# A change to a kernel

A Trainium2 kernel in raw Bass. Each change is traced through the code before it is run; then its result is given, and at the end why.

## The inputs

From the reference program:

~~~python
D_MODEL = 1024
BATCH = 1
SEQ = 512
DEPTH = 1
CHUNK = 64
Q_BLOCK = 128
SB_HEADS = 8
SB_HEAD_DIM = 64
SB_WIDTH = SB_HEADS * SB_HEAD_DIM
HG_HEADS = 4
HG_HEAD_DIM = 128
HG_WIDTH = HG_HEADS * HG_HEAD_DIM
N_BRANCH = 2
D_FF = 4 * D_MODEL
IN_COLS = 3 * SB_WIDTH + 4 * HG_WIDTH + N_BRANCH * D_MODEL
EPS = 1e-6
DEPTH_2 = 2
GRID_W = 64
CTX_LEN = 256
N_MIXERS = 2
N_A = (DEPTH_2 + 1) // 2
N_B = DEPTH_2 // 2
MLA_HEADS = 8
QK_NOPE = 128
QK_ROPE = 64
V_DIM = 128
QK_DIM = QK_NOPE + QK_ROPE
Q_LORA = 384
KV_LORA = 256
ROPE_THETA = 10000.0
GM_CHUNK = 128
GM_GROUPS = 8
GM_HALF = 2 * D_MODEL
GM_GROUP_DIM = GM_HALF // GM_GROUPS
FFN_HIDDEN = 4 * D_MODEL
N_MOD = 6
_drawn_inputs = setup_inputs
def setup_inputs(seed=0):
    out = dict(first_inputs(seed))
    for name, value in second_inputs(seed + 1).items():
        if name != "x":
            out[name + "_2"] = value
    return out
def setup_inputs(seed=0):
    import zlib
    import numpy as np
    out = dict(_drawn_inputs(seed))
    spreads = {}
    factors = {'b_gate': 6.064,
     'lb_logits': 2.766,
     'hg_norm_g': 3.349,
     'ctx_2': 4.913,
     'norm_mix_g_2': 3.259,
     'mla_q_a_norm_2': 8.0,
     'mla_kv_a_norm_2': 8.0,
     'mla_q_norm_2': 8.0,
     'mla_k_norm_2': 8.0,
     'gm_ln_g_2': 5.454,
     'gm_ln_b_2': 24.207,
     'gm_bs_2': 5.698,
     'norm_ffn_g_2': 4.561}
    for name, (base, spread) in spreads.items():
        noise = np.random.default_rng([zlib.crc32(name.encode()), seed]).standard_normal(out[name].shape)
        drawn = base * np.exp(spread * noise) if base else spread * noise
        out[name] = __import__('jax').numpy.asarray(drawn.astype(out[name].dtype))
    for name, factor in factors.items():
        out[name] = (out[name] * factor).astype(out[name].dtype)
    return out
~~~

## The kernel

This version passes the check below. Parts that the changes do not touch are left out, as marked.

~~~python
from contextlib import ExitStack
import concourse.bass as bass
from concourse import mybir
P = 128
T = 512
TC = 256
TK = T + TC
KT = 8
NC4 = T // P
SB_HEADS = 8
HG_HEADS = 4
MLA_HEADS = 8
EPS = 1e-6
D_MODEL = 1024
UNIT = 1024
W_SLOTS = 4
RAW_SLOTS = 4
CHUNK_UNITS = 2
HGRN_LEVELS = (64, 32, 16, 8, 4, 2, 1)
ADA_CHUNKS = 28
# ... lines 21 to 33 left out
FIRST = {}
_at = 0
for _name, _n in STREAM:
    FIRST[_name] = _at
# ... lines 38 to 48 left out
N_VECS = _at
# ... lines 50 to 54 left out
N_CONST_A = _at
# ... lines 56 to 59 left out
N_CONST_B = _at
def build_program(nc, weights, ada, x_t, ctx_t, vecs_in, const_a, const_b, ident_in, ws_t, bs_in, out):
    ctx = ExitStack()
    with ctx:
        KB = 1024
        a0 = (nc.sbuf_base + 31) // 32 * 32
        def at(name, off, cols, dt=F32):
            return nc.alloc_sbuf_tensor_at(name, [P, cols], dt, offset=a0 + off)
# ... lines 68 to 70 left out
        XH0, HH0, HL0, H0 = 64 * KB, 96 * KB, 112 * KB, 128 * KB
        M0 = 144 * KB
        x_hi = at("x_hi", XH0, KT * T, F32R)
        x_lo = at("x_lo", XH0 + 16 * KB, KT * T, F32R)
# ... lines 75 to 82 stand in the diff
        ones = at("ones", S0, P)
        ident = at("ident", S0 + 512, P)
        neg_ones = at("neg_ones", S0 + 1024, P)
        vecs = at("vecs", S0 + 1536, N_VECS)
        mods = at("mods", S0 + 1536 + 4 * N_VECS + 12, 4 * ADA_CHUNKS)
        derived = at("derived", S0 + 1536 + 4 * N_VECS + 12 + 448, 120)
        cst_a = at("cst_a", M0, N_CONST_A)
# ... lines 90 to 108 left out
        ada_w = at("ada_w", M0, 2 * 4096)
# ... lines 110 to 112 left out
        cst_b = at("cst_b", M0, N_CONST_B)
# ... lines 114 to 119 left out
        ctxx = at("ctxx", M0 + 36 * KB, KT * TC)
# ... lines 121 to 123 left out
        kpe_sq = at("kpe_sq", M0 + 32 * KB, TK)
        q_sq = at("q_sq", M0 + 36 * KB, 3 * T)
# ... lines 126 to 132 stand in the diff
        qr = at("qr", XH0 + 16 * KB, 4 * T)
        kr_a = at("kr_a", XH0 + 24 * KB, 2 * TK)
        kn = at("kn", HH0, MLA_HEADS * TK)
# ... lines 136 to 141 left out
        wst = at("wst", M0 + 32 * KB, KT * P)
        rs_b = at("rs_b", M0 + 36 * KB, KT * P)
        bs_b = at("bs_b", M0 + 40 * KB, KT * P)
        extra = at("extra", M0 + 44 * KB, 16 * P)
        g_u = at("g_u", M0 + 52 * KB, T)
# ... lines 147 to 159 stand in the diff
               "off_score", "off_kept", "ho_out", "ho_sq", "ho_total", "ho_log", "ho_scale", "ho_norm",
               "hg_sig", "hg_gate", "ho_high", "ho_low"]
# ... lines 162 to 171 left out
        sem = {n: ctx.enter_context(nc.semaphore(n)) for n in names}
        def v(name, j=0, n=1):
            o = VECS[name][0] + j
            return vecs[:, o:o + n]
        def tile(t, j, w=T):
            return t[:, j * w:(j + 1) * w]
        D_C, D_CC, D_LB, D_OLB, D_GAIN, D_RQ, D_AT = 0, 8, 16, 20, 24, 64, 96
        def dcol(o, n=1):
            return derived[:, o:o + n]
        def mod_col(layer, part, j):
            fb = part * KT + j
            chunk = fb // 4
            return (layer * 2 + chunk // 6) * 4 * ADA_PER_IT + (chunk % 6) * 4 + fb % 4
# ... lines 185 to 187 left out
        def mcol(c):
            return mods[:, c:c + 1]
# ... lines 190 to 194 left out
        def firsts(table):
            n, found = 0, {}
            for name, k in table:
                found[name] = n
                n += k
            found["end"] = n
# ... lines 201 to 227 stand in the diff
                for s in range(RAW_SLOTS):
                    sp.wait_ge(sem["w_ready"], r * 8 - 8 + 2 * s + 2)
                    load_chunk(r * RAW_SLOTS + s, s)
            for c in range(rounds * RAW_SLOTS, n_chunks):
                sp.wait_ge(sem["w_ready"], 2 * (c - RAW_SLOTS) + 2)
                load_chunk(c, c % RAW_SLOTS)
        @block.gpsimd
        def _(pool):
            def split_unit(u, k, first=False):
                if k % 2 == 0:
                    slot = k // 2
                    pool.wait_ge(sem["raw_in%d" % slot], (u - k) * 2 + 16)
                src = raw[:, k * UNIT:(k + 1) * UNIT]
# ... lines 241 to 257 left out
        def _(pe):
# ... lines 259 to 264 left out
            def group(dst, u, parts, first=True, last=True, new_unit=True, each=None, ready=None):
                if new_unit:
                    start_unit(u, ready)
                n = len(parts)
                for i, (j, hi, lo) in enumerate(parts):
                    if each is not None:
                        each(i)
                    m = pe.matmul(dst, w(w_hi, u, j), lo, start=first and i == 0, stop=False)
                    if new_unit and i == 0:
                        m.then_inc(sem["unit_started"], 1)
                    pe.matmul(dst, w(w_hi, u, j), hi, start=False, stop=False)
                    m = pe.matmul(dst, w(w_lo, u, j), hi, start=False, stop=last and i == n - 1)
                return m
            def a_bank(n):
                wait_pos(pe, "a_free", n - 3)
                return ps[:, n % 4, :]
            def d_bank(n):
                wait_pos(pe, "d_free", n - 1)
                return ps[:, 4 + n % 2, :]
            def x_parts(hi=x_hi, lo=x_lo, k=KT, w_=T, first_tile=0):
                return [(first_tile + j, tile(hi, j, w_), tile(lo, j, w_)) for j in range(k)]
            def stat(name, w_=T):
                i = NI[name]
# ... lines 288 to 298 stand in the diff
                    pe.wait_ge(sem["n_done"], NT[name] + i + 1)
                return each
# ... lines 301 to 326 left out
                                m.then_inc(sem["a_full"], 1)
            pe.wait_ge(sem["ones_set"], 2)
# ... lines 329 to 341 left out
                    pe.wait_ge(sem["a_free"], A["hg_f"])
# ... lines 343 to 375 left out
            def cst(name, j=0, n=P):
                if name == "neg_one":
# ... lines 378 to 383 stand in the diff
                    sb_scores(h + 1)
# ... lines 385 to 387 left out
            for j in range(4):
                group(a_bank(A["hg_f"] + j), FIRST["hg_f"] + j, x_parts()).then_inc(sem["a_full"], 1)
# ... lines 390 to 392 left out
            pe.wait_ge(sem["a_free"], A["merge"])
            pe.wait_ge(sem["d_free"], D["hg_g"])
# ... lines 395 to 402 left out
                        pe.wait_ge(sem["d_free"], D["hg_q"] + 4)
# ... lines 404 to 470 left out
            def feed_forward(name, norm, n_ff, with_ada):
                u0, a0_, d0_ = FIRST[name], A[name], D[name]
                with pe.Fori(0, 4) as it:
                    for j in range(8):
                        n = a0_ + it * 8 + j
                        pe.wait_ge(sem["a_free"], n - 3)
                        parts = x_parts()
                        group(ps[:, (a0_ + j) % 4, :], u0 + j, parts, ready=u0 + it * 16 + j,
                              each=norm_waits(norm) if j == 0 else None).then_inc(sem["a_full"], 1)
                    for j in range(8):
                        n = d0_ + it * 8 + j
                        pe.wait_ge(sem["d_free"], n - 1)
                        def hidden(i):
                            pe.wait_ge(sem["f_low"], it * 8 + n_ff * 32 + i + 1)
                        group(ps[:, 4 + (d0_ + j) % 2, :], u0 + 8 + j, x_parts(h_hi, h_lo),
                              ready=u0 + it * 16 + 8 + j, each=hidden if j == 0 else None)\
                            .then_inc(sem["d_full"], 1)
                    if with_ada:
                        pe.wait_ge(sem["ada_step"], it * 8 * ADA_PER_IT + 8 * ADA_PER_IT)
                        pe.wait_ge(sem["bank7_free"], it + 1)
                        for c in range(4 * ADA_PER_IT):
                            m = pe.matmul(ps[:, 7, c:c + 1], ada_acc[:, c * P:(c + 1) * P], ones[:, 0:1],
                                          start=True, stop=True)
                        m.then_inc(sem["ada_cols"], 1)
# ... lines 495 to 515 stand in the diff
                m = None
                for k in range(3):
                    t = 3 * b + k
                    u = FIRST["q_b"] + t // 8
                    if b == 0:
                        pe.wait_ge(sem["n_done"], NT["cq"] + k + 1)
# ... lines 522 to 527 stand in the diff
                        own = cst_b[:, CONSTS["half"][0] + hh:CONSTS["half"][0] + hh + 1]
# ... lines 529 to 548 left out
                        pe.wait_ge(sem["n_done"], NT["ck"] + 2)
                    group(dst, FIRST["k_b"] + h // 4, parts, new_unit=(h % 4 == 0 and half == 0))\
                        .then_inc(sem["a_full"], 1)
                pe.wait_ge(sem["a_free"], A["k_b"] + 2 * h + 2)
# ... lines 553 to 580 left out
                    m.then_inc(sem["a_full"], 1)
# ... lines 582 to 587 left out
                    pe.wait_ge(sem["a_free"], A["ff1"])
# ... lines 589 to 630 left out
            for j in range(KT):
                group(d_bank(D["mla_o"] + j), FIRST["mla_o"] + j, x_parts(o_hi, o_lo),
                      each=attended if j == 0 else None).then_inc(sem["d_full"], 1)
            pe.wait_ge(sem["o_low"], MLA_HEADS)
            stat("ffn0")
# ... lines 636 to 647 stand in the diff
                pe.wait_ge(sem["n_done"], NT["mix1"] + k + 1)
            token_major(FIRST["gm_v"], A["gm_v"], 4)
            for half in range(2):
                for j in range(8):
                    f = half * 8 + j
# ... lines 653 to 658 stand in the diff
                                      gv[:, c * 2048 + f * P:c * 2048 + (f + 1) * P],
                                      wst[:, (f // 2) * P:(f // 2 + 1) * P], start=True, stop=True)
                    m.then_inc(sem["d_full"], 1)
                def mixed(i, half=half):
                    pe.wait_ge(sem["gu_low"], half * 8 + i + 1)
# ... lines 664 to 673 stand in the diff
            xs = (lambda j: tile(x_hi, j), lambda j: tile(x_lo, j))
            gain = lambda n: (lambda j: dcol(D_GAIN + 8 * n + j))
# ... lines 676 to 683 stand in the diff
                       (lambda j: tile(cq_hi, j), lambda j: tile(cq_lo, j))),
                "ck": (lambda j: tile(ck_raw, j, TK), TK, 256, lambda j: v("kv_a_norm", j), None,
                       (lambda j: tile(ck_hi, j, TK), lambda j: tile(ck_lo, j, TK))),
                "ffn0": (main, T, 1024, gain(2), lambda j: mcol(mod_col(0, 3, j)), xs),
# ... lines 688 to 695 stand in the diff
            return ps[:, b:b + 2, :].rearrange("p b t -> p (b t)")
# ... lines 697 to 702 left out
        def _(act):
            def ordered(s, value):
                act.wait_ge(sem[s], value)
            def copy(out_, in_):
# ... lines 707 to 726 stand in the diff
                pieces = [(6, 0, min(w_, T))] + ([(7, T, w_)] if w_ > T else [])
                for bank, lo_, hi_ in pieces:
                    m = act.activation(n_r[:, lo_:hi_], ps[:, bank, 0:hi_ - lo_], ACT.Ln, bias=EPS,
# ... lines 730 to 738 stand in the diff
                    if shift is None:
                        m = copy(dst[0](j), t)
                    else:
                        m = act.activation(dst[0](j), t, ACT.Identity, bias=shift(j))
                    m.then_inc(sem["n_high"], 1)
            def a_tile(n):
                act.wait_ge(sem["a_full"], n + 1)
# ... lines 746 to 749 left out
            def copy_out(n, dst, scale=None):
# ... lines 751 to 753 left out
                else:
# ... lines 755 to 761 stand in the diff
                copy_out(A["sb_qk"] + 4 + j, tile(sb_k, j))
# ... lines 763 to 770 left out
                m.then_inc(sem["act_order"], 1)
                ordered("act_order", 2 * h + 1)
                act.activation(sb_e[:, :], sb_e[:, :], ACT.Exp, scale=-1.0).then_inc(sem["act_order"], 1)
# ... lines 774 to 797 left out
            act.activation(dcol(D_OLB, 4), dcol(D_LB, 4), ACT.Sigmoid, scale=-1.0).then_inc(sem["act_order"], 1)
# ... lines 799 to 805 left out
                act.activation(tile(hg_k, j), t, ACT.Sigmoid, scale=-1.0).then_inc(sem["a_free"], 1)
# ... lines 807 to 813 left out
                act.wait_ge(sem["d_free"], D["hg_q"] + j + 1)
# ... lines 815 to 835 left out
            act.dma_start(hres[:, :], x_t).then_inc(sem["x_loaded"], 16)
# ... lines 837 to 844 left out
                    act.wait_ge(sem["d_free"], D["hg_g"] + j - 1)
# ... lines 846 to 848 left out
            for j in range(KT):
                for g, name in enumerate(("gate_a", "gate_b")):
# ... lines 851 to 854 left out
                    if j >= 2:
                        act.wait_ge(sem["d_free"], D["merge"] + 2 * (j - 2) + g + 1)
                    act.activation(tile(m_t, (j % 2) * 2 + g), t, ACT.Sigmoid, bias=v(name, j))\
                        .then_inc(sem["a_free"], 1)
# ... lines 859 to 876 stand in the diff
                        act.activation(tile(f_r, j % 2), ps[:, (a0_ + j) % 4, :], ACT.Relu)\
                            .then_inc(sem["a_free"], 1)
                        act.wait_ge(sem["a_free"], n + a0_ + 1)
                        act.wait_ge(sem["d_full"], it * 8 + d0_)
                        act.activation(tile(h_hi, j), tile(f_r, j % 2), ACT.Square).then_inc(sem["f_high"], 1)
                    if with_ada:
# ... lines 883 to 896 stand in the diff
            for j in range(3):
                n = A["kv_a"] + 2 * j
# ... lines 899 to 908 stand in the diff
                t = a_tile(A["q_b"] + b)
# ... lines 910 to 918 left out
                act.activation(tile(q_sq, w_in), t, ACT.Square).then_inc(sem["a_free"], 1)
# ... lines 920 to 928 left out
                    act.activation(k_sq[:, lo_:hi_], t, ACT.Square).then_inc(sem["a_free"], 1)
# ... lines 930 to 934 left out
                    .then_inc(sem["act_order"], 1)
# ... lines 936 to 946 left out
            def at_exp(s):
# ... lines 948 to 952 left out
                act.activation(tile(at_p, s % 2, TK), ps_pair(b)[:, 0:TK], ACT.Exp,
                               bias=dcol(D_AT + 4 * (s % 2) + 1), scale=dcol(D_RQ + s),
                               accum_out=dcol(D_AT + 4 * (s % 2) + 2)).then_inc(sem["s_exp"], 1)
            def at_copy(s):
# ... lines 957 to 959 left out
                for half in range(2):
                    act.wait_ge(sem["t_full"], 2 * s + half + 1)
                    dst = at_pt[:, half * 3 * T:(half + 1) * 3 * T].rearrange("p (k t) -> p k t", k=3)
                    src = ps[:, 4 + half, 0:3 * P].rearrange("p (k t) -> p k t", k=3)
# ... lines 964 to 968 left out
            for s in range(4 * MLA_HEADS):
# ... lines 970 to 972 left out
                if s % 4 == 1 and s > 4:
# ... lines 974 to 984 stand in the diff
                    n = A["gm_v"] + cb * 4 + c
                    act.activation(gv[:, c * 2048 + cb * T:c * 2048 + (cb + 1) * T], a_tile(n), ACT.Gelu)\
                        .then_inc(sem["a_free"], 1)
# ... lines 988 to 990 left out
            act.activation(var, var, ACT.Ln, bias=EPS).then_inc(sem["gv_log"], 1)
            ordered("gv_log", 1)
            act.activation(var, var, ACT.Exp, scale=-0.5).then_inc(sem["gv_rstd"], 1)
            for half in range(2):
                for j in range(8):
                    f = half * 8 + j
                    t = a_tile(A["gm_u"] + f)
# ... lines 998 to 1001 left out
                    act.activation(g_u[:, :], t, ACT.Gelu).then_inc(sem["a_free"], 1)
                    act.wait_ge(sem["gu_mul"], f + 1)
# ... lines 1004 to 1010 stand in the diff
                act.dma_start(out[:, j * T:(j + 1) * T], tile(hres, j)).then_inc(sem["stored"], 16)
            act.wait_ge(sem["stored"], 16 * KT)
        @block.vector
        def _(dve):
            class Order:
                n = 0
            def ordered(ins):
# ... lines 1018 to 1043 stand in the diff
                    if j + 1 < k:
                        scaled(j + 1)
                    dve.wait_ge(sem["n_high"], NH[name] + j + 1)
                    high = dst[0](j).bitcast(F32)
                    if shift is None:
                        m = dve.tensor_tensor(dst[1](j), norm_t(name, j), high, ALU.subtract)
                    else:
# ... lines 1051 to 1056 stand in the diff
            dve.memset(ones[:, :], 1.0).then_inc(sem["ones_set"], 1)
            dve.memset(neg_ones[:, :], -1.0).then_inc(sem["ones_set"], 1)
# ... lines 1059 to 1065 stand in the diff
                    dve.wait_ge(sem["sp_decay"], h - 1)
                o = (h % 2) * 1280
# ... lines 1068 to 1098 left out
                dve.wait_ge(sem["a_free"], A["hg_f"] + j + 1)
# ... lines 1100 to 1104 left out
                    .then_inc(sem["d_free"], 1)
# ... lines 1106 to 1161 left out
                    .then_inc(sem["d_free"], 1)
                dve.wait_ge(sem["d_free"], D["hg_g"] + j + 1)
# ... lines 1164 to 1167 left out
            for j in range(KT):
                for g in range(2):
                    n = 2 * j + g
                    dve.wait_ge(sem["a_free"], A["merge"] + n + 1)
# ... lines 1172 to 1175 left out
                        .then_inc(sem["d_free"], 1)
                dve.wait_ge(sem["d_free"], D["merge"] + 2 * j + 2)
                dve.tensor_tensor(tile(m_t, 4), tile(m_t, 4), tile(m_t, 5), ALU.add).then_inc(sem["mg_sum"], 1)
# ... lines 1179 to 1181 left out
            def add_out(n, j, gate, bank=None):
                dve.wait_ge(sem["d_full"], n + 1)
# ... lines 1184 to 1196 stand in the diff
                        r, part = divmod(slot_no - 1, 2)
                        cvec = D_CC if r == 6 else D_C
                        acc = tile(ada_acc, r)
                        if part == 0:
                            dve.wait_ge(sem["ada_in%d" % (r % 2)], it * (64 if r % 2 == 0 else 48) + 16 * (r // 2) + 16)
                            if r == 0:
                                dve.wait_ge(sem["bank7_free"], it + 1)
# ... lines 1204 to 1213 left out
                            dve.sem_inc(sem["ada_used"], 1)
                    for j in range(8):
                        n = it * 8 + j
                        dve.wait_ge(sem["a_free"], n + a0_ + 1)
# ... lines 1218 to 1220 left out
                        dve.wait_ge(sem["f_high"], n + n_ff * 32 + 1)
# ... lines 1222 to 1224 left out
                    for j in range(8):
                        dve.wait_ge(sem["d_full"], it * 8 + d0_ + j + 1)
# ... lines 1227 to 1237 stand in the diff
                                              ("ffn0", lambda j: mod_col(0, 4, j)), ("mix1", lambda j: mod_col(1, 1, j)),
                                              ("ffn1", lambda j: mod_col(1, 4, j)))):
# ... lines 1240 to 1257 stand in the diff
                if pr:
# ... lines 1259 to 1261 left out
                dve.tensor_tensor(tile(qr, pr), tile(qr, pr), q_tmp[:, :], ALU.add).then_inc(sem["qb_rope"], 1)
# ... lines 1263 to 1298 left out
                    o_low_of(s // 4 - 1)
# ... lines 1300 to 1312 stand in the diff
                dve.scalar_tensor_tensor(extra[:, f * P:(f + 1) * P], rs_b[:, g * P:(g + 1) * P], v("ln_b", f),
                                         bs_b[:, g * P:(g + 1) * P], ALU.mult, ALU.add)\
                    .then_inc(sem["gm_extra"], 1)
            dve.wait_ge(sem["a_free"], A["gm_u"])
# ... lines 1317 to 1330 left out
            for half in range(2):
                for j in range(8):
# ... lines 1333 to 1336 left out
                    src = ps[:, 4 + n % 2, :].rearrange("p (c t) -> p c t", c=NC4)
# ... lines 1338 to 1340 left out
                                             ALU.mult, ALU.add).then_inc(sem["d_free"], 1)
                    dve.wait_ge(sem["d_free"], n + 1)
                    dve.wait_ge(sem["a_free"], A["gm_u"] + f + 1)
# ... lines 1344 to 1346 left out
                    dve.tensor_tensor(g_s[:, :], g_t[:, :], g_u[:, :], ALU.mult).then_inc(sem["gu_mul"], 1)
                    dve.wait_ge(sem["gu_high"], f + 1)
                    dve.tensor_tensor(tile(h_lo, j), g_s[:, :], tile(h_hi, j).bitcast(F32), ALU.subtract)\
# ... lines 1350 to 1357 stand in the diff
def _pack(tiles):
# ... lines 1359 to 1416 left out
    chunks, bias = [], []
    for it in range(4):
# ... lines 1419 to 1453 left out
        for half in (0, 32):
# ... lines 1455 to 1465 left out
    half = np.stack([np.arange(P) < 64, np.arange(P) >= 64], 1)
    b = np.concatenate([rot, np.cos(ang), np.sin(ang), half], 1).astype(np.float32)
    return np.ascontiguousarray(a), np.ascontiguousarray(b), np.eye(P, dtype=np.float32)
def _arrays(inputs):
    import numpy as np
    ada, ada_bias = _ada(inputs)
    ca, cb, ident = _constants()
# ... lines 1473 to 1493 left out
~~~

## The check

Each version is built for the chip and then run in the instruction-level simulator with its race detector on. The run must end, and the outputs must be finite and agree with the reference within bounds. A version can fail by a data race, a semaphore race, a deadlock, NaN or inf, wrong values, a read of memory that it has not written, or a refusal by the build. The simulator fills memory that was never written with NaN and refuses most reads of bytes that still belong to an earlier tile. The race detector takes semaphore waits and drains, with what follows from them, as order. Queue order serves between TensorE's matmuls and transposes, except in the row-tile case below; on another engine it does not order a compute instruction's write after an earlier compute instruction's read, whatever the distance. It also counts as data races, when nothing orders them, two engines on one PSUM bank and 32-partition quadrant, reads included; two matmuls from different row tiles of one tiling mode into one bank and quadrant; and two Pool instructions in which different Q7 cores both read or both write the same 16 partitions, the cores being counted from each operand's start partition. A wait on an engine's compute instruction covers its earlier compute instructions. Most reads of SBUF or PSUM bytes last written under another tensor's name are refused, padding included.

## Change 1, to the kernel above

~~~diff
--- before.py
+++ after.py
@@ -75,8 +75,13 @@
         h_hi = at("h_hi", HH0, KT * T, F32R)
         h_lo = at("h_lo", HL0, KT * T, F32R)
         hres = at("hres", H0, KT * T)
-        n_sq = at("n_sq", HL0, 2 * TK)
-        n_acc = at("n_acc", HL0 + 6 * KB, TK)
+        n_sq = at("n_sq", M0 + 54 * KB, 2 * T)
+        n_acc = at("n_acc", M0 + 58 * KB, T)
+        l_sq = at("l_sq", HL0, 2 * TK)
+        l_acc = at("l_acc", HL0 + 6 * KB, TK)
+        g_sq = at("g_sq", M0 + 46 * KB, 2 * T)
+        g_acc = at("g_acc", M0 + 50 * KB, T)
+        g_x = at("g_x", HL0, 2 * T)
         n_r = at("n_r", HL0 + 9 * KB, TK)
         n_t = at("n_t", HL0 + 12 * KB, 2 * T)
         S0 = M0 + 60 * KB
@@ -126,7 +131,7 @@
         q_rp = at("q_rp", M0 + 42 * KB, 2 * T)
         k_sq = at("k_sq", M0 + 46 * KB, TK)
         k_r = at("k_r", M0 + 49 * KB, TK)
-        q_tmp = at("q_tmp", HH0 + 24 * KB, T)
+        q_tmp = at("q_tmp", XH0 + 30 * KB, T)
         c_hi = at("c_hi", HH0, KT * TC, F32R)
         c_lo = at("c_lo", HH0 + 8 * KB, KT * TC, F32R)
         qn = at("qn", XH0, MLA_HEADS * T)
@@ -147,13 +152,14 @@
         g_t = at("g_t", M0 + 54 * KB, T)
         g_s = at("g_s", M0 + 56 * KB, T)
         g_st = at("g_st", M0 + 58 * KB, 64)
-        bs_row = at("bs_row", M0 + 52 * KB, KT * P)
+        bs_row = at("bs_row", M0, KT * P)
         ps = ctx.enter_context(nc.psum_tensor("ps", [P, 8, T], F32))
         names = (
-            ["raw_in%d" % i for i in range(RAW_SLOTS)]
+            ["raw_in%d" % i for i in range(RAW_SLOTS)] + ["x_in%d" % i for i in range(4)]
             + ["split_turn", "w_high", "w_ready", "unit_started", "a_full", "a_free", "d_full", "d_free"]
-            + ["x_loaded", "small_loaded", "ones_set", "act_order", "dve_order"]
+            + ["x_loaded", "vecs_loaded", "small_loaded", "ones_set", "act_order", "dve_order"]
             + ["n_squared", "n_added", "n_total", "n_log", "n_scale", "n_scaled", "n_high", "n_done"]
+            + ["g_squared", "g_added", "g_inverse", "g_sum", "g_log", "g_scale", "final_done"]
             + ["sp_scores", "sp_log", "sp_soft", "sp_decay", "sp_weights", "sp_out", "sp_high", "sp_low"]
             + ["hp_zero", "lb_diff", "lb_ready", "silu_c", "silu_done", "hf_sig", "hf_f", "hf_k", "hf_qs", "hf_log", "hf_b"]
             + ["lv_diff", "lv_exp", "lv_pair", "lv_score", "lv_kept", "off_diff", "off_exp", "ho_ready",
@@ -201,27 +207,31 @@
             return found
         A = firsts(A_TILES)
         D = firsts(D_TILES)
-        NORMS = [("norm1", 8), ("norm2", 8), ("final", 8), ("mix0", 8), ("ctx", 8), ("cq", 3), ("ck", 2),
+        NORMS = [("norm1", 8), ("norm2", 8), ("final", 8), ("ctx", 8), ("cq", 3), ("ck", 2),
                  ("ffn0", 8), ("mix1", 8), ("ffn1", 8)]
         NSQ = firsts([(n, k - 1) for n, k in NORMS])
         NT = firsts(NORMS)
         NI = {n: i for i, (n, _) in enumerate(NORMS)}
+        def squares_at(name):
+            return (l_sq, l_acc) if name in ("cq", "ck") else (n_sq, n_acc)
         def wait_pos(eng, s, value):
             if not isinstance(value, int) or value > 0:
                 eng.wait_ge(sem[s], value)
         block = ctx.enter_context(nc.Block())
         @block.sync
         def _(sp):
-            sp.dma_start(hres[:, :], x_t).then_inc(sem["x_loaded"], 16)
+            for i in range(4):
+                sp.dma_start(hres[:, 2 * i * T:2 * (i + 1) * T], x_t[:, 2 * i * T:2 * (i + 1) * T])\
+                    .then_inc(sem["x_in%d" % i], 16)
             def load_chunk(c, slot):
                 sp.dma_start(raw[:, slot * 2 * UNIT:(slot + 1) * 2 * UNIT], weights[c, :, :])\
                     .then_inc(sem["raw_in%d" % slot], 16)
-            load_chunk(0, 0)
-            sp.dma_start(vecs[:, :], vecs_in).then_inc(sem["small_loaded"], 16)
-            sp.dma_start(ident[:, :], ident_in).then_inc(sem["small_loaded"], 16)
-            sp.dma_start(cst_a[:, :], const_a).then_inc(sem["small_loaded"], 16)
-            for c in range(1, RAW_SLOTS):
+            sp.dma_start(vecs[:, :], vecs_in).then_inc(sem["vecs_loaded"], 16)
+            for c in range(RAW_SLOTS):
                 load_chunk(c, c)
+                if c == 1:
+                    sp.dma_start(ident[:, :], ident_in).then_inc(sem["small_loaded"], 16)
+                    sp.dma_start(cst_a[:, :], const_a).then_inc(sem["small_loaded"], 16)
             n_chunks = (N_UNITS + 1) // CHUNK_UNITS
             rounds = n_chunks // RAW_SLOTS
             with sp.Fori(1, rounds) as r:
@@ -288,11 +298,14 @@
                 pe.wait_ge(sem["n_added"], NSQ[name] + dict(NORMS)[name] - 1)
                 if i:
                     pe.wait_ge(sem["n_scale"], i)
+                acc = squares_at(name)[1]
+                m = pe.matmul(ps[:, 6, 0:min(w_, T)], ones[:, :], acc[:, 0:min(w_, T)], start=True, stop=True)
                 if w_ > T:
-                    pe.matmul(ps[:, 6, :], ones[:, :], n_acc[:, 0:T], start=True, stop=True)
-                    m = pe.matmul(ps[:, 7, 0:w_ - T], ones[:, :], n_acc[:, T:w_], start=True, stop=True)
-                else:
-                    m = pe.matmul(ps[:, 6, 0:w_], ones[:, :], n_acc[:, 0:w_], start=True, stop=True)
+                    m = pe.matmul(ps[:, 7, 0:w_ - T], ones[:, :], acc[:, T:w_], start=True, stop=True)
+                if name == "final":
+                    pe.wait_ge(sem["bank7_free"], 5)
+                    pe.wait_ge(sem["g_added"], KT - 1)
+                    m = pe.matmul(ps[:, 7, :], ones[:, :], g_acc[:, :], start=True, stop=True)
                 m.then_inc(sem["n_total"], 1)
             def norm_waits(name):
                 def each(i):
@@ -378,6 +391,7 @@
                     return neg_ones[:, :]
                 o = CONSTS[name][0] + j
                 return cst_a[:, o:o + n]
+            pe.wait_ge(sem["small_loaded"], 32)
             sb_scores(0)
             for h in range(SB_HEADS):
                 if h + 1 < SB_HEADS:
@@ -495,21 +509,20 @@
             stat("norm2")
             feed_forward("ff0", "norm2", 0, True)
             stat("final")
-            stat("mix0")
+            for j in range(3):
+                group(a_bank(A["q_a"] + j), FIRST["q_a"] + j, x_parts(), each=norm_waits("final") if j == 0 else None)\
+                    .then_inc(sem["a_full"], 1)
             stat("ctx", TC)
-            for j in range(3):
-                group(a_bank(A["q_a"] + j), FIRST["q_a"] + j, x_parts(), each=norm_waits("mix0") if j == 0 else None)\
-                    .then_inc(sem["a_full"], 1)
             for j in range(3):
                 n = A["kv_a"] + 2 * j
                 group(a_bank(n), FIRST["kv_a"] + j, x_parts()).then_inc(sem["a_full"], 1)
                 group(a_bank(n + 1)[:, 0:TC], FIRST["kv_a"] + j, x_parts(c_hi, c_lo, w_=TC), new_unit=False,
                       each=norm_waits("ctx") if j == 0 else None).then_inc(sem["a_full"], 1)
+                if j == 0:
+                    stat("cq")
             pe.wait_ge(sem["kpe_scaled"], 1)
             pe.wait_ge(sem["cstb_loaded"], 16)
             pe.matmul(ps[:, 4, :], cst_b[:, 0:P], kpe[:, TC:TK], start=True, stop=True).then_inc(sem["kpe_rot"], 1)
-            stat("cq")
-            stat("ck", TK)
             for b in range(12):
                 pr, w_in = b // 3, b % 3
                 dst = a_bank(A["q_b"] + b)
@@ -522,6 +535,8 @@
                     m = group(dst, u, [(t % 8, tile(cq_hi, k), tile(cq_lo, k))], first=k == 0, last=k == 2,
                               new_unit=t % 8 == 0)
                 m.then_inc(sem["a_full"], 1)
+                if b == 2:
+                    stat("ck", TK)
                 if w_in == 2:
                     pe.wait_ge(sem["a_free"], A["q_b"] + 3 * pr + 3)
                     for hh in range(2):
@@ -636,12 +651,12 @@
             feed_forward("ff1", "ffn0", 1, False)
             stat("mix1")
             pe.wait_ge(sem["gm_loaded"], 32)
+            pe.wait_ge(sem["d_free"], D["gm_u"])
             for i in range(2):
-                pe.wait_ge(sem["n_scale"], NI["mix1"] + 1)
-                pe.matmul(ps[:, 6 + i, :], ones[:, :], wst[:, i * T:(i + 1) * T], start=True, stop=True)\
+                pe.matmul(ps[:, 4 + i, :], ones[:, :], wst[:, i * T:(i + 1) * T], start=True, stop=True)\
                     .then_inc(sem["gm_rows"], 1)
+            pe.wait_ge(sem["n_scale"], NI["mix1"] + 1)
             for i in range(2):
-                pe.wait_ge(sem["gm_copy"], i + 1)
                 pe.matmul(ps[:, 6 + i, :], ones[0:1, :], bs_row[0:1, i * T:(i + 1) * T], start=True, stop=True)\
                     .then_inc(sem["gm_rows"], 1)
             for k in range(KT):
@@ -653,6 +668,7 @@
                     group(a_bank(A["gm_u"] + f), FIRST["gm_u"] + half * 16 + j, x_parts()).then_inc(sem["a_full"], 1)
                     dst = d_bank(D["gm_u"] + half * 16 + j)
                     if f == 0:
+                        pe.wait_ge(sem["gm_copy"], 4)
                         pe.wait_ge(sem["gv_norm"], 4)
                     for c in range(NC4):
                         m = pe.matmul(dst[:, c * P:(c + 1) * P],
@@ -664,10 +680,9 @@
                 for j in range(8):
                     group(d_bank(D["gm_u"] + half * 16 + 8 + j), FIRST["gm_u"] + half * 16 + 8 + j,
                           x_parts(h_hi, h_lo), each=mixed if j == 0 else None).then_inc(sem["d_full"], 1)
-            pe.wait_ge(sem["gm_copy"], 4)
             stat("ffn1")
             feed_forward("ff2", "ffn1", 2, False)
-        NH = firsts([(n, 0 if n == "final" else k) for n, k in NORMS])
+        NH = NT
         NK = dict(NORMS)
         def norm_spec(name):
             main = lambda j: tile(hres, j)
@@ -676,8 +691,7 @@
             return {
                 "norm1": (main, T, 1024, lambda j: v("norm1", j), None, xs),
                 "norm2": (main, T, 1024, lambda j: v("norm2", j), None, xs),
-                "final": (main, T, 1024, lambda j: v("final", j), None, None),
-                "mix0": (main, T, 1024, gain(0), lambda j: mcol(mod_col(0, 0, j)), xs),
+                "final": (main, T, 1024, gain(0), lambda j: mcol(mod_col(0, 0, j)), xs),
                 "ctx": (lambda j: tile(ctxx, j, TC), TC, 1024, gain(1), lambda j: mcol(ctx_col(0, j)),
                         (lambda j: tile(c_hi, j, TC), lambda j: tile(c_lo, j, TC))),
                 "cq": (lambda j: tile(cq_raw, j), T, 384, lambda j: v("q_a_norm", j), None,
@@ -688,8 +702,12 @@
                 "mix1": (main, T, 1024, gain(3), lambda j: mcol(mod_col(1, 0, j)), xs),
                 "ffn1": (main, T, 1024, gain(4), lambda j: mcol(mod_col(1, 3, j)), xs),
             }[name]
+        def square_of(name, j):
+            squares, w_ = squares_at(name)[0], norm_spec(name)[1]
+            step = TK if squares is l_sq else T
+            return squares[:, ((j - 1) % 2) * step:((j - 1) % 2) * step + w_]
         def norm_t(name, j):
-            return tile(n_sq, j % 2, TK) if name == "ck" else n_t[:, (j % 2) * T:(j % 2) * T + norm_spec(name)[1]]
+            return tile(l_sq, j % 2, TK) if name == "ck" else n_t[:, (j % 2) * T:(j % 2) * T + norm_spec(name)[1]]
         seg = [0, 512, 896, 1152]
         AX_X = mybir.AxisListType.X
         def ps_pair(b):
@@ -707,20 +725,37 @@
                 return act.activation(out_, in_, ACT.Copy)
             def exp_tables():
                 act.preload_act_table_set("natural_log_exp_and_others")
+            def load_ada(chunk, slot):
+                act.dma_start(tile(ada_w, slot, 4096), ada[bass.ds(chunk, 1), :, :].rearrange("a p n -> (a p) n"))\
+                    .then_inc(sem["ada_in%d" % slot], 16)
             def norm(name, ready):
                 src, w_, feats, _, shift, dst = norm_spec(name)
                 i, k = NI[name], NK[name]
+                squares, acc = squares_at(name)
                 for j in range(k):
                     ready(j)
                     if j == 0:
                         if i:
                             act.wait_ge(sem["n_total"], i)
-                        buf = n_acc[:, 0:w_]
+                        buf = acc[:, 0:w_]
                     else:
                         if j >= 3:
                             act.wait_ge(sem["n_added"], NSQ[name] + j - 2)
-                        buf = n_sq[:, ((j - 1) % 2) * TK:((j - 1) % 2) * TK + w_]
+                        buf = square_of(name, j)
                     act.activation(buf, src(j), ACT.Square).then_inc(sem["n_squared"], 1)
+                    if name == "final":
+                        if j >= 3:
+                            act.wait_ge(sem["g_added"], j - 2)
+                        act.activation(tile(g_sq, (j - 1) % 2) if j else g_acc[:, :], src(j), ACT.Square,
+                                       scale=v("final", j)).then_inc(sem["g_squared"], 1)
+                if name == "norm2":
+                    for chunk in range(2):
+                        load_ada(chunk, chunk)
+                if name == "final":
+                    act.wait_ge(sem["ada_used"], ADA_CHUNKS + 1)
+                    act.dma_start(cst_b[:, :], const_b).then_inc(sem["cstb_loaded"], 16)
+                    act.wait_ge(sem["ada_cols"], 4)
+                    act.dma_start(ctxx[:, :], ctx_t).then_inc(sem["ctx_loaded"], 16)
                 act.wait_ge(sem["n_total"], i + 1)
                 if i:
                     act.wait_ge(sem["n_done"], NT[name])
@@ -730,9 +765,17 @@
                                        scale=1.0 / feats)
                 m.then_inc(sem["n_log"], 1)
                 ordered("n_log", i + 1)
+                if name == "final":
+                    act.activation(g_x[:, 0:T], n_r[:, 0:w_], ACT.Exp, scale=-1.0).then_inc(sem["g_inverse"], 1)
+                    ordered("g_inverse", 1)
                 act.activation(n_r[:, 0:w_], n_r[:, 0:w_], ACT.Exp, scale=-0.5).then_inc(sem["n_scale"], 1)
-                if dst is None:
-                    return
+                if name == "final":
+                    act.wait_ge(sem["g_sum"], 1)
+                    act.activation(g_x[:, T:2 * T], g_x[:, 0:T], ACT.Ln, bias=EPS, scale=1.0 / feats)\
+                        .then_inc(sem["g_log"], 1)
+                    ordered("g_log", 1)
+                    act.activation(g_x[:, T:2 * T], g_x[:, T:2 * T], ACT.Exp, scale=-0.5)\
+                        .then_inc(sem["g_scale"], 1)
                 for j in range(k):
                     act.wait_ge(sem["n_scaled"], NH[name] + j + 1)
                     t = norm_t(name, j)
@@ -755,7 +798,7 @@
                     m = act.activation(dst, t, ACT.Copy, scale=scale)
                 m.then_inc(sem["a_free"], 1)
             exp_tables()
-            norm("norm1", lambda j: (act.wait_ge(sem["x_loaded"], 16), act.wait_ge(sem["small_loaded"], 48)))
+            norm("norm1", lambda j: act.wait_ge(sem["x_in%d" % (j // 2)], 16))
             for j in range(4):
                 copy_out(A["sb_qk"] + j, tile(sb_q, j), scale=0.125)
             for j in range(4):
@@ -859,18 +902,14 @@
                 act.wait_ge(sem["mg_sum"], j + 1)
                 copy(tile(m_hi, j), tile(m_t, 4)).then_inc(sem["mg_high"], 1)
             exp_tables()
-            def load_ada(chunk, slot):
-                act.dma_start(tile(ada_w, slot, 4096), ada[bass.ds(chunk, 1), :, :].rearrange("a p n -> (a p) n"))\
-                    .then_inc(sem["ada_in%d" % slot], 16)
             def feed_forward(name, n_ff, with_ada):
                 a0_, d0_ = A[name], D[name]
-                with act.Fori(0, 4) as it:
+                def groups(it, last):
                     for j in range(8):
-                        if with_ada:
-                            r = 0 if j == 0 else (j + 1) // 2 if j % 2 else None
-                            if r is not None:
-                                act.wait_ge(sem["ada_used"], it * 7 + max(r - 2, -1) + 2)
-                                load_ada(it * 7 + r, r % 2)
+                        if with_ada and j in (3, 5, 7):
+                            r = (j + 1) // 2
+                            act.wait_ge(sem["ada_used"], it * 7 + r)
+                            load_ada(it * 7 + r, r % 2)
                         n = it * 8 + j
                         act.wait_ge(sem["a_full"], n + a0_ + 1)
                         act.wait_ge(sem["f_square"], n + n_ff * 32 + 1)
@@ -883,14 +922,16 @@
                         for r in (5, 6):
                             act.wait_ge(sem["ada_used"], it * 7 + r)
                             load_ada(it * 7 + r, r % 2)
+                        if not last:
+                            for r in (1, 0):
+                                act.wait_ge(sem["ada_used"], it * 7 + 8 - r)
+                                load_ada(it * 7 + 7 + r, r)
+                with act.Fori(0, 3) as it:
+                    groups(it, False)
+                groups(3, True)
             norm("norm2", lambda j: act.wait_ge(sem["d_free"], D["w_out"] + j + 1))
             feed_forward("ff0", 0, True)
-            act.wait_ge(sem["ada_used"], ADA_CHUNKS + 1)
-            act.dma_start(cst_b[:, :], const_b).then_inc(sem["cstb_loaded"], 16)
-            act.wait_ge(sem["ada_cols"], 4)
-            act.dma_start(ctxx[:, :], ctx_t).then_inc(sem["ctx_loaded"], 16)
-            norm("final", lambda j: act.wait_ge(sem["d_free"], D["mla_o"]))
-            norm("mix0", lambda j: act.wait_ge(sem["n_done"], NT["final"] + j + 1))
+            norm("final", lambda j: act.wait_ge(sem["d_free"], D["mla_o"] - 8 + j + 1))
             norm("ctx", lambda j: act.wait_ge(sem["ctx_loaded"], 16))
             for j in range(3):
                 copy_out(A["q_a"] + j, tile(cq_raw, j))
@@ -899,10 +940,12 @@
                 dst = kpe_raw if j == 2 else ck_raw[:, j * TK:(j + 1) * TK]
                 copy(dst[:, TC:TK], a_tile(n)).then_inc(sem["a_free"], 1)
                 copy(dst[:, 0:TC], a_tile(n + 1)[:, 0:TC]).then_inc(sem["a_free"], 1)
+                if j == 0:
+                    ordered("a_free", A["kv_a"])
+                    norm("cq", lambda j: None)
             ordered("a_free", A["q_b"])
             act.activation(kpe[:, :], kpe_raw[:, :], ACT.Copy, scale=v("k_rope")).then_inc(sem["kpe_scaled"], 1)
             act.activation(kpe_sq[:, :], kpe_raw[:, :], ACT.Square).then_inc(sem["kpe_squared"], 1)
-            norm("cq", lambda j: None)
             norm("ck", lambda j: None)
             for b in range(12):
                 pr, w_in = b // 3, b % 3
@@ -974,11 +1017,10 @@
                     o_high_of(s // 4 - 1)
             o_high_of(MLA_HEADS - 1)
             norm("ffn0", lambda j: act.wait_ge(sem["d_free"], D["mla_o"] + j + 1))
-            feed_forward("ff1", 1, False)
-            act.wait_ge(sem["d_free"], D["gm_u"])
             act.dma_start(wst[:, :], ws_t).then_inc(sem["gm_loaded"], 16)
             act.dma_start(bs_row[0:1, :], bs_in).then_inc(sem["gm_loaded"], 16)
-            norm("mix1", lambda j: None)
+            feed_forward("ff1", 1, False)
+            norm("mix1", lambda j: act.wait_ge(sem["d_free"], D["gm_u"] - 8 + j + 1))
             act.preload_act_table(ACT.Gelu)
             for cb in range(4):
                 for c in range(NC4):
@@ -1004,7 +1046,7 @@
                     act.wait_ge(sem["d_full"], D["gm_u"] + half * 16)
                     copy(tile(h_hi, j), g_s[:, :]).then_inc(sem["gu_high"], 1)
             exp_tables()
-            norm("ffn1", lambda j: act.wait_ge(sem["d_free"], D["ff2"]))
+            norm("ffn1", lambda j: act.wait_ge(sem["d_free"], D["ff2"] - 8 + j + 1))
             feed_forward("ff2", 2, False)
             for j in range(KT):
                 act.wait_ge(sem["d_free"], D["end"] - 8 + j + 1)
@@ -1018,26 +1060,36 @@
                 Order.n += 1
                 ins.then_inc(sem["dve_order"], 1)
                 dve.wait_ge(sem["dve_order"], Order.n)
-            def norm(name):
+            def add_square(name, j):
+                w_ = norm_spec(name)[1]
+                acc = squares_at(name)[1][:, 0:w_]
+                dve.wait_ge(sem["n_squared"], NT[name] + j + 1)
+                if j > 1:
+                    dve.wait_ge(sem["n_added"], NSQ[name] + j - 1)
+                dve.tensor_tensor(acc, acc, square_of(name, j), ALU.add).then_inc(sem["n_added"], 1)
+                if name == "final":
+                    dve.wait_ge(sem["g_squared"], j + 1)
+                    if j > 1:
+                        dve.wait_ge(sem["g_added"], j - 1)
+                    dve.tensor_tensor(g_acc[:, :], g_acc[:, :], tile(g_sq, (j - 1) % 2), ALU.add)\
+                        .then_inc(sem["g_added"], 1)
+            def norm(name, added=0):
                 src, w_, _, gain, shift, dst = norm_spec(name)
                 i, k = NI[name], NK[name]
-                for j in range(1, k):
-                    dve.wait_ge(sem["n_squared"], NT[name] + j + 1)
-                    if j > 1:
-                        dve.wait_ge(sem["n_added"], NSQ[name] + j - 1)
-                    sq = n_sq[:, ((j - 1) % 2) * TK:((j - 1) % 2) * TK + w_]
-                    dve.tensor_tensor(n_acc[:, 0:w_], n_acc[:, 0:w_], sq, ALU.add).then_inc(sem["n_added"], 1)
+                for j in range(added + 1, k):
+                    add_square(name, j)
                 dve.wait_ge(sem["n_scale"], i + 1)
-                if dst is None:
-                    for j in range(k):
-                        dve.scalar_tensor_tensor(src(j), src(j), gain(j), n_r[:, 0:w_], ALU.mult, ALU.mult)\
-                            .then_inc(sem["n_done"], 1)
-                    return
+                scale = n_r[:, 0:w_]
+                if name == "final":
+                    dve.tensor_tensor(g_x[:, 0:T], ps[:, 7, :], g_x[:, 0:T], ALU.mult).then_inc(sem["g_sum"], 1)
+                    dve.wait_ge(sem["g_scale"], 1)
+                    scale = g_x[:, T:2 * T]
+                    ordered(dve.tensor_tensor(scale, scale, n_r[:, :][:, 0:T], ALU.mult))
                 def scaled(j):
                     if j >= 2:
                         dve.wait_ge(sem["n_high"], NH[name] + j - 1)
                         dve.wait_ge(sem["n_done"], NT[name] + j - 1)
-                    dve.scalar_tensor_tensor(norm_t(name, j), src(j), gain(j), n_r[:, 0:w_], ALU.mult, ALU.mult)\
+                    dve.scalar_tensor_tensor(norm_t(name, j), src(j), gain(j), scale, ALU.mult, ALU.mult)\
                         .then_inc(sem["n_scaled"], 1)
                 scaled(0)
                 for j in range(k):
@@ -1051,6 +1103,10 @@
                         m = dve.scalar_tensor_tensor(dst[1](j), norm_t(name, j), shift(j), high, ALU.add,
                                                      ALU.subtract)
                     m.then_inc(sem["n_done"], 1)
+                if name == "final":
+                    for j in range(KT):
+                        dve.scalar_tensor_tensor(src(j), src(j), v("final", j), n_r[:, 0:T], ALU.mult, ALU.mult)\
+                            .then_inc(sem["final_done"], 1)
             def d_tile(n):
                 dve.wait_ge(sem["d_full"], n + 1)
                 return ps[:, 4 + n % 2, :]
@@ -1059,7 +1115,9 @@
             dve.sem_inc(sem["f_square"], 2)
             dve.sem_inc(sem["ada_used"], 1)
             dve.sem_inc(sem["bank7_free"], 1)
+            dve.wait_ge(sem["vecs_loaded"], 16)
             norm("norm1")
+            dve.wait_ge(sem["small_loaded"], 32)
             def soft(h):
                 dve.wait_ge(sem["sp_log"], h + 1)
                 if h >= 2:
@@ -1184,13 +1242,15 @@
                 src = ps[:, bank if bank is not None else 4 + n % 2, :]
                 dve.scalar_tensor_tensor(tile(hres, j), src, gate, tile(hres, j), ALU.mult, ALU.add)\
                     .then_inc(sem["d_free"], 1)
-            dve.wait_ge(sem["x_loaded"], 32)
+            dve.wait_ge(sem["x_loaded"], 16)
             for j in range(KT):
                 add_out(D["w_out"] + j, j, 1.0)
-            norm("norm2")
-            def feed_forward(name, n_ff, gate, with_ada):
+                if j >= 2:
+                    add_square("norm2", j - 1)
+            norm("norm2", KT - 2)
+            def feed_forward(name, n_ff, gate, with_ada, next_norm):
                 a0_, d0_ = A[name], D[name]
-                with dve.Fori(0, 4) as it:
+                def groups(it, last):
                     def ada_part(slot_no):
                         if not with_ada or not 1 <= slot_no <= 14:
                             return
@@ -1227,11 +1287,16 @@
                         dve.scalar_tensor_tensor(tile(hres, j), ps[:, 4 + (d0_ + j) % 2, :], gate(j), tile(hres, j),
                                                  ALU.mult, ALU.add).then_inc(sem["d_free"], 1)
                         ada_part(8 + j)
+                        if last and next_norm is not None and j >= 2:
+                            add_square(next_norm, j - 1)
                     if with_ada:
                         dve.wait_ge(sem["ada_cols"], it + 1)
                         dve.tensor_copy(mods[:, bass.ds(it * 28, 28)], ps[:, 7, 0:28]).then_inc(sem["bank7_free"], 1)
+                with dve.Fori(0, 3) as it:
+                    groups(it, False)
+                groups(3, True)
             dve.wait_ge(sem["silu_done"], 1)
-            feed_forward("ff0", 0, lambda j: 1.0, True)
+            feed_forward("ff0", 0, lambda j: 1.0, True, "final")
             dve.wait_ge(sem["bank7_free"], 5)
             ordered(dve.tensor_tensor(mods[:, :], mods[:, :], v("ada_b", 0, 4 * ADA_CHUNKS), ALU.add))
             for n, (name, cols) in enumerate((("mix0", lambda j: mod_col(0, 1, j)), ("mix0", lambda j: ctx_col(1, j)),
@@ -1240,18 +1305,19 @@
                 for j in (0, 4):
                     m = dve.scalar_tensor_tensor(dcol(D_GAIN + 8 * n + j, 4), mods[:, cols(j):cols(j) + 4], 1.0,
                                                  v(name, j, 4), ALU.add, ALU.mult)
-            m.then_inc(sem["mod_ready"], 1)
-            norm("final")
+            ordered(m)
+            dve.tensor_tensor(dcol(D_GAIN, 8), dcol(D_GAIN, 8), v("final", 0, 8), ALU.mult)\
+                .then_inc(sem["mod_ready"], 1)
             dve.wait_ge(sem["mod_ready"], 1)
-            norm("mix0")
+            norm("final", KT - 2)
             norm("ctx")
+            norm("cq")
             cos = cst_b[:, P:P + T]
             sin = cst_b[:, P + T:P + 2 * T]
             dve.wait_ge(sem["kpe_rot"], 1)
             dve.tensor_tensor(q_tmp[:, :], ps[:, 4, :], sin, ALU.mult)
             ordered(dve.tensor_tensor(kpe[:, TC:TK], kpe[:, TC:TK], cos, ALU.mult))
             dve.tensor_tensor(kpe[:, TC:TK], kpe[:, TC:TK], q_tmp[:, :], ALU.add).then_inc(sem["kpe_done"], 1)
-            norm("cq")
             norm("ck")
             for pr in range(4):
                 dve.wait_ge(sem["qb_rot"], pr + 1)
@@ -1300,13 +1366,15 @@
             o_low_of(MLA_HEADS - 1)
             for j in range(KT):
                 add_out(D["mla_o"] + j, j, mcol(mod_col(0, 2, j)))
-            norm("ffn0")
-            feed_forward("ff1", 1, lambda j: mcol(mod_col(0, 5, j)), False)
-            norm("mix1")
+                if j >= 2:
+                    add_square("ffn0", j - 1)
+            norm("ffn0", KT - 2)
+            feed_forward("ff1", 1, lambda j: mcol(mod_col(0, 5, j)), False, "mix1")
+            norm("mix1", KT - 2)
             for i in range(4):
                 dve.wait_ge(sem["gm_rows"], i + 1)
                 dst = (rs_b if i < 2 else bs_b)[:, (i % 2) * T:(i % 2 + 1) * T]
-                dve.tensor_copy(dst, ps[:, 6 + i % 2, :]).then_inc(sem["gm_copy"], 1)
+                dve.tensor_copy(dst, ps[:, 4 + i, :]).then_inc(sem["gm_copy"], 1)
             dve.wait_ge(sem["gm_copy"], 4)
             for f in range(16):
                 g = f // 2
@@ -1350,8 +1418,10 @@
                         .then_inc(sem["gu_low"], 1)
                 for j in range(8):
                     add_out(D["gm_u"] + half * 16 + 8 + j, j, mcol(mod_col(1, 2, j)))
-            norm("ffn1")
-            feed_forward("ff2", 2, lambda j: mcol(mod_col(1, 5, j)), False)
+                    if half and j >= 2:
+                        add_square("ffn1", j - 1)
+            norm("ffn1", KT - 2)
+            feed_forward("ff2", 2, lambda j: mcol(mod_col(1, 5, j)), False, None)
 def _units(w, k_tiles, m_tiles):
     t = w.reshape(k_tiles, P, m_tiles, P).transpose(2, 0, 1, 3).reshape(k_tiles * m_tiles, P, P)
     return _pack(t)
~~~

### Trace

1. Hunks in order.
- Buffers: n_sq at M0+54..58 KB, n_acc at M0+58..60 KB; new l_sq and l_acc (HL0+0..9 KB), g_sq (M0+46..50), g_acc (M0+50..52), g_x (HL0+0..4). q_tmp moves to XH0+30 KB, bs_row to M0.
- Semaphores x_in0..3, vecs_loaded, g_*, final_done. NORMS loses mix0; squares_at is added.
- SP: hres in four DMAs; vecs first; ident and cst_a after chunk 1.
- PE: stat reworked, "final" adds bank 7; small_loaded wait; q_a before stat ctx; stat cq inside kv_a; stat ck after q_b 2; gm rows use banks 4..7.
- NH = NT; "final" gets gain(0), mix0 shift and xs.
- ACT: ada preload, fused final/mix0, Fori(0,3) plus groups(3, True), wst and bs_row loaded before ff1, finer ready waits.
- DVE: add_square inside residual loops, fused norm, final_done writes, gm_copy from 4+i.

2. Startup. small_loaded now gets 2×16 = 32, and PE and DVE wait 32. vecs_loaded gets 16, which DVE waits on before norm1. ACT's norm1 needs only hres: tile j waits x_in(j//2), and each of those has one DMA. x_loaded keeps only ACT's reload, and DVE waits 16. ACT's later uses of vecs follow n_scaled from DVE, which is after vecs_loaded. Any PE use of cst_a or ident before `sb_scores(0)` would stand in left-out lines.

3. Does an add_square wait on ACT while ACT waits on DVE? At the last trip of ff0, DVE's second loop runs `ada_part(8 + j)` before add_square(j-1). ACT first issues r=5 (needs ada_used 26, set by slot 8 at j=0) and r=6 (needs 27, set by slot 10 at j=2). The first add_square is also at j=2 but after slot 10, so ACT is released. ACT's square 1 needs d_free of tile 1, already given. A middle trip: add 3 at j=4 needs square 3, which needs d_free of tile 3 and n_added of add 1. The last: add 7 comes from `norm("final", KT - 2)`. It closes without a cycle. w_out, mla_o, ff1 and gm_u use the same shape with no ada.

4. Ada slots. ada_used starts at 1, and chunk r of trip it raises it to it·7+r+2. r=2 at j=3 waits it·7+2, which is r=0 done, same slot. The next trip's r=1 waits it·7+7 (r=5 done, slot 1), and r=0 waits it·7+8 (r=6 done, slot 0). Loads are 4 on the even slot (64) and 3 on the odd (48) per trip, matching DVE's `it * (64 if r % 2 == 0 else 48)`. Trip 3 loads nothing further: 28 chunks. The preload follows d_free of all w_out tiles, so M0's PE readers are finished. ADA_CHUNKS+1 = 29 then guards cst_b, and ada_cols 4 guards ctxx.

5. The fused arithmetic. n = ln(ms+EPS), and g_x first half = exp(-n) = r². ACT squares with `scale=v("final", j)`, so bank 7 holds the sum of (g·x)². DVE multiplies by r², and ACT takes ln(sum/1024+EPS) and exp(-0.5·). The product with r, times gain0·final, is mix0 of the normed stream. D_GAIN's first 8 columns are multiplied by final after `ordered(m)`, which covers the earlier gain ops. The ScalarE page of the Trainium skill gives func(scale·in + bias) with a per-partition scale, so the operand is legal. The values agree.

6. PSUM bank 7. PE waits `bank7_free` 5 (1 initial plus 4 copies) and g_added 7 before writing. DVE reads it after n_scale, which follows n_total. It is next written in stat ck, after n_scale of cq, reached only after g_sum. The first new input to DVE is one PSUM tensor and one SBUF tensor, legal.

7. Are final_done's reads of n_r raced by ctx's Ln? ACT's n_done wait is satisfied before those eight ops end. But Ln also waits n_total of ctx; PE issues that after n_added of ctx, and DVE issues those adds after the eight ops. A wait on an engine's compute instruction covers its earlier compute instructions, so it is ordered. Writes to hres(j) follow scaled(j): DVE has waited n_high for j=7, which ACT gives after n_scaled.

8. HL0 reuse. g_x and n_r are written after n_total of final, which needs all down tiles drained, so h_lo is dead. l_sq overwrites g_x in cq; ACT has by then waited every n_scaled and n_done of final. c_lo ends at HH0+16 KB = HL0, so cq's squares do not touch what PE reads for kv_a 1 and 2. kn (to HL0+8 KB) is written after ck.

9. cq and ck order. PE issues kv_a tiles 0 and 1, then stat cq; ACT copies both, waits a_free for the three cq_raw copies, then norms. PE's kv_a 2 needs a_free A[kv_a]-1, held. PE's q_b 2 needs A[q_b]-1, given before norm ck; ACT's ck needs stat ck, issued before PE waits A[q_b]+3. ck_raw is guarded by `ordered("a_free", A["q_b"])`. DVE's order cq, kpe, ck fits. q_tmp lies on x_lo tile 7: kpe_rot follows every kv_a matmul, closing the overwrite. kr_a ends exactly at XH0+30 KB.

10. Gated MLP. wst and bs_row are loaded after d_free of all mla_o tiles. gv covers bs_row at M0; ACT's first Gelu waits a_full of gm_v, and PE ran the bs_row matmuls earlier, so that is covered. Rows 0,1 go to banks 4,5 after d_free D[gm_u]; rows 2,3 to banks 6,7 after n_scale of mix1. DVE copies 4+i for i=0..3. gm_copy 4 is awaited at f==0 before bank 4 is rewritten, and that serves stat ffn1's bank 6 too.

11. n_sq over g_t, g_s and g_st in ffn1. ACT writes after d_free of D[ff2]-7, that is half 1's first add_out, behind DVE's last g_s reads; DVE waited gu_high for ACT's reads. n_acc reuse waits n_total of the prior norm; slot reuse waits n_added j-2.

12. What stays unseen: whether m_hi/m_lo, o_hi/o_lo or the f buffers reach M0+54..60 KB. ada_acc's 28·512 B = 14 KB would fit M0+32..46 KB, but the defining lines are left out. g_sq over a feed-forward buffer would still be covered by d_free and f_high.

13. Weighing: no printed line gives a race, cycle or wrong count. The riskiest access is final_done's read of n_r beside ctx's Ln, closed by `act.wait_ge(sem["n_total"], i + 1)`. The unseen placement of the neighbours of n_sq leaves some doubt, for a race if any. The forecast is a pass.

Verdict before the run: it passes the check (chance of passing: 79 in 100).

### Result

The version passed the check.

## Why change 1 passed

A near version failed with a data race:

~~~text
RaceCondition: Single-core race (core 0)
WRITE(q_tmp_112) without proper synchronization with prior op WRITE(l_acc_60) which is Activation instruction #409, but this WRITE is only synchronized with Activation instructions through #407.
Prior Instruction I-7681 : ACT Activation wait:S[n_total]>=5 out=[dt.float32@l_acc_60_set:[[768, 128], [1, 768]]] in=[dt.float32@ck_raw_105_set:[[1536, 128], [1, 768]], 0, 1, 0] func=ActivationFunctionType.Square  update:S[n_squared]++1
[cut]
~~~

From that version to this one:

~~~diff
--- before.py
+++ after.py
@@ -132,5 +132,5 @@
         k_sq = at("k_sq", M0 + 46 * KB, TK)
         k_r = at("k_r", M0 + 49 * KB, TK)
-        q_tmp = at("q_tmp", HH0 + 24 * KB, T)
+        q_tmp = at("q_tmp", XH0 + 30 * KB, T)
         c_hi = at("c_hi", HH0, KT * TC, F32R)
         c_lo = at("c_lo", HH0 + 8 * KB, KT * TC, F32R)
~~~

The easiest place to break was the RoPE scratch `q_tmp`. Norm "cq" now comes before the kpe products on DVE (`norm("cq")`, then `dve.wait_ge(sem["kpe_rot"], 1)`). On ACT, "ck" follows "cq" with no wait on the kpe products: its first Square waits only `n_total` ≥ 5 before writing `l_acc`.

`l_acc` is at HL0+6..9 KB. The near version's `q_tmp`, HH0+24..26 KB, equals HL0+8..10 KB, so the last 1 KB of `l_acc` was shared. The message names that pair: DVE's WRITE of `q_tmp` against ACT's #409, the Square into `l_acc` over 768 columns, with DVE synchronised only through #407. The check's rule that between compute instructions off TensorE only waits and drains, with what follows from them, are order decides it.

`at("q_tmp", XH0 + 30 * KB, T)` removes the overlap. The new bytes are `x_lo` tile 7. Its last PE readers there are the kv_a matmuls, issued before the `kpe_rot` matmul, and a wait on an engine's compute instruction covers its earlier compute instructions. `kr_a` ends at XH0+30 KB.

The earlier kernel had the same overlap, with `n_acc` there. DVE did the kpe products before `norm("cq")`, so cq's `n_added` and `n_total` ordered them before ck's wide Square.

On a chip. No chip run of this version is shown, and a pass in the simulator leaves that open.

The trace in hindsight. The forecast was right. Step 9 decided it: it checked the moved `q_tmp` against `x_lo` tile 7, `kpe_rot` and `kr_a`. It never compared the old address with `l_acc`, and step 13 named `final_done` beside ctx's Ln as the riskiest access, so the near fault went unmentioned.

Step 11 is false in "n_sq over g_t, g_s and g_st": `n_sq` is M0+54..58 KB, and `g_st` at M0+58 KB lies under `n_acc`. The d_free count D["ff2"]-7 is right for that `n_acc` write; the first `n_sq` write needs D["ff2"]-6.

Step 10's "gv covers bs_row at M0" and step 12's placement of `ada_acc` rest on left-out lines. The pass settles step 12's doubt for the simulator only.

To carry over. When a norm is moved ahead of work on another engine, list every scratch buffer that shares bytes with its accumulator or the next norm's, at the widest tile used, and check which wait still orders the two writes.
